# A change to a kernel

A Trainium2 kernel in Tile. Each change is traced through the code before it is run; then its result is given, and at the end why.

## The inputs

From the reference program:

~~~python
D_MODEL = 2048
BATCH = 1
SEQ = 256
DEPTH = 1
N_BRANCH = 4
BRANCH_W = 512
ML_HEADS = 4
ML_DQK = 64
ML_DV = 128
ML_CHUNK = 128
ML_CONV = 3
ATT_WINDOW = (128, 512, 2048)
ATT_DIL = (1, 4, 16)
ATT_NGROUP = 3
ATT_HEADS = 8
ATT_DH = 64
ATT_W = ATT_NGROUP * ATT_HEADS * ATT_DH
SG_CHUNK = 128
SG_GROUPS = 4
SG_DG = BRANCH_W // SG_GROUPS
POOL_WINDOWS = (2, 4, 8, 16)
POOL_DG = BRANCH_W // len(POOL_WINDOWS)
N_EGROUPS = 4
EXP_PER_GROUP = 8
N_EXPERTS = N_EGROUPS * EXP_PER_GROUP
TOP_K = 2
D_EXPERT = 512
MOE_BLOCK = 128
ALPHA = (2.0 * DEPTH) ** 0.25
BETA = (8.0 * DEPTH) ** -0.25
LN_EPS = 1e-5
NEG = -1e30
IN_SIZES = (ML_HEADS * ML_DQK, ML_HEADS * ML_DQK, ML_HEADS * ML_DV, ML_HEADS * ML_DV, 2 * 2 * ML_HEADS,
            ATT_W, ATT_W, ATT_W, BRANCH_W, BRANCH_W, BRANCH_W)
D_IN = sum(IN_SIZES)
IN_SPLITS = tuple(int(c) for c in np.cumsum(IN_SIZES)[:-1])
kernel_name = "hybrid_bidir_mlstm_dilattn_sgmlp_pool_hmoe"
_first_inputs = setup_inputs
~~~

The reference program's inputs, by name, type and shape:

~~~text
x: float32 [1, 256, 2048]
w_in: float32 [1, 2048, 7696]
ml_conv_w: float32 [1, 3, 512]
ml_gate_b: float32 [1, 2, 2, 4]
ml_norm_w: float32 [1, 512]
sg_ln_g: float32 [1, 512]
sg_ln_b: float32 [1, 512]
sg_w: float32 [1, 4, 128, 128]
sg_b: float32 [1, 4, 128]
pool_w: float32 [1, 4, 128, 128]
pool_scale: float32 [1, 512]
w_gate: float32 [1, 2048, 8192]
b_gate: float32 [1, 8192]
w_branch: float32 [1, 4, 512, 2048]
w_out: float32 [1, 2048, 2048]
ln1_g: float32 [1, 2048]
ln1_b: float32 [1, 2048]
w_router_group: float32 [1, 2048, 4]
b_router_group: float32 [1, 4]
w_router_expert: float32 [1, 2048, 32]
b_router_expert: float32 [1, 32]
w_exp_gate: float32 [1, 32, 2048, 512]
w_exp_up: float32 [1, 32, 2048, 512]
w_exp_down: float32 [1, 32, 512, 2048]
ln2_g: float32 [1, 2048]
ln2_b: float32 [1, 2048]
~~~

## The kernel

This version passes the check below. Parts that the changes do not touch are left out, as marked.

~~~python
from contextlib import ExitStack
from itertools import count
import concourse.bass as bass
import concourse.tile as tile
from concourse import mybir
from concourse.bass import ds
from concourse.masks import make_identity
from concourse._compat import with_exitstack
F32 = mybir.dt.float32
F32R = mybir.dt.float32r
I32 = mybir.dt.int32
BF = mybir.dt.bfloat16
AF = mybir.ActivationFunctionType
OP = mybir.AluOpType
AX = mybir.AxisListType.X
PSUM = bass.MemoryType.PSUM
P = 128
T = 256
D = 2048
KT = D // P
NB = 4
NE = 32
CAP = 64
DE = 512
ALPHA = 2.0 ** 0.25
EPS = 1e-5
NEG = -1e30
MQ, MV, MO, AQ, AK, AV, SU, SV, PP = 0, 512, 1024, 1552, 3088, 4624, 6160, 6672, 7184
KC = 2
RAWN, SPLN = 6, 3
IN_ORDER = [MQ, MV, MO, SU, SV, PP] + [c + 512 * g for c in (AV, AK, AQ) for g in range(3)]
MIXERS = 0, 2, 3, 1
RINGS, LATE, RESIDUAL = (5, 8, 3, 1, 1), 8, 3
TURN = (0, 5), (1, 8), (2, 3), (3, 1), (4, 1)
LAST = (0, 512), (512, 512), (1024, 512), (1536, 256), (1792, 256)
EARLY = 25, 40, 3
AHEAD = (0, 6, 12), (0, 6, 12), (0, 8), ()
START = 40
@with_exitstack
def kernel_body(ctx: ExitStack, tc: tile.TileContext, a, out):
    nc = tc.nc
    V, S, G, PE = nc.vector, nc.scalar, nc.gpsimd, nc.tensor
    def pool(name, bufs=1, **kw):
        return ctx.enter_context(tc.tile_pool(name=name, bufs=bufs, **kw))
    loads_in_order = ExitStack()
    loads_in_order.enter_context(tc.manual_schedule(engines={mybir.EngineType.SP}))
    glob = pool("glob")
# ... lines 48 to 50 left out
    splp = dense.enter_context(tc.tile_pool(name="splp", bufs=SPLN))
    rawp = dense.enter_context(tc.tile_pool(name="rawp", bufs=RAWN))
    bigm = dense.enter_context(tc.tile_pool(name="bigm", bufs=1))
    big = bigx.enter_context(tc.tile_pool(name="big", bufs=1))
    pacc = pool("pacc", 2, space=PSUM)
    psm = pool("psm", 4, space=PSUM)
    def big_tile(tag, dt, name):
        return big.tile([P, 4096], dt, tag=tag, name=name)
    def mid_tile(tag, dt, name):
        return bigm.tile([P, 12 * T if tag[-1] == "a" else 4 * T + 8], dt, tag=tag, name=name)
    def sm(name):
        return psm.tile([P, 512], F32, tag="sm", name=name)
    def acc2(name):
        return pacc.tile([P, 1024], F32, tag="acc", name=name)
    bg = []
    def tick():
        while bg:
            try:
                next(bg[0])
                return
            except StopIteration:
                bg.pop(0)
    def drain():
        while bg:
            tick()
    zeros = splp.tile([P, P], mybir.dt.bfloat16, tag="lo", name="zeros")
# ... lines 77 to 81 left out
    xl = big_tile("b2", F32R, "xl").rearrange("p (k t) -> p k t", k=KT)
    def split(hi, lo, src):
        S.activation(hi, src, AF.Copy)
        V.tensor_tensor(lo, src, hi.bitcast(F32), op=OP.subtract)
    def load_x(k0, n):
        r = rawp.tile([P, n, T], F32, tag="raw", name="xraw")
        nc.sync.dma_start(r, a["xT"].rearrange("(p k) t -> p k t", p=P)[:, k0:k0 + n])
        split(xh[:, k0:k0 + n], xl[:, k0:k0 + n], r)
    def load_split(view, k0, c0, xload=False):
        w = 512
        r = rawp.tile([P, KC, w], F32, tag="raw", name="wraw")
        h = splp.tile([P, KC, w], F32R, tag="hi", name="whi")
        l = splp.tile([P, KC, w], F32R, tag="lo", name="wlo")
# ... lines 95 to 100 left out
        if xload and k0 == KT - 2 * KC:
            started.append(G.tensor_copy(glob.tile([1, 1], F32, name="mark"), r[0:1, 0, 0:1]).ins)
# ... lines 103 to 121 left out
    def side_load(dst, src):
        with tc.issue_after(started[0]):
            nc.gpsimd.dma_start(dst, src)
    def next_block():
        while len(ready) < SPLN - 1:
            spec = next(blocks, None)
            if spec is None:
                break
            ready.append(load_split(*spec))
        return ready.pop(0)
    def dense_T(nk, rh, rl):
        ps = acc2("ps_t")
        for k0 in range(0, nk, KC):
# ... lines 135 to 144 left out
        return ps
    def dense_N(nk, rh, rl, between=None, halves=False):
        ps = [acc2("ps_n")]
        if halves:
# ... lines 149 to 174 left out
    ident = glob.tile([P, P], F32, name="ident")
    epsc = glob.tile([P, 1], F32, name="epsc")
    cols = glob.tile([P, 116], F32, name="cols")
# ... lines 178 to 181 left out
    wr = glob.tile([P, KT, 36], F32, tag="wr", name="wr")
    wrs = glob.tile([P, 2, 36], F32, name="wrs")
    g1k = glob.tile([P, KT], F32, name="g1k")
    b1k = glob.tile([P, KT], F32, name="b1k")
    rbias = glob.tile([1, 36], F32, name="rbias")
    def constants():
# ... lines 188 to 190 left out
        rows = rawp.tile([116, P], F32, tag="raw", name="rows")
# ... lines 192 to 201 left out
    def router_constants():
# ... lines 203 to 210 left out
        ones = rawp.tile([P, P], F32, tag="raw", name="ones")
        G.memset(ones, 1.0)
        wtmp = rawp.tile([P, KT, 36], F32, tag="raw", name="wtmp")
# ... lines 214 to 226 left out
    vap = pool_x.enter_context(tc.tile_pool(name="vap", bufs=1, side="right"))
    va = vap.tile([P, 3, 2, 512], F32, name="va")
    mixx = ExitStack()
    mix = mixx.enter_context(tc.tile_pool(name="mix", bufs=1, side="right"))
# ... lines 231 to 238 left out
    def conv_silu():
        for m in range(4):
            V.tensor_scalar(qk[:, m], qkp[:, m, 0:256], convw[:, m:m + 1], None, op0=OP.mult)
            for j in (1, 2):
                V.scalar_tensor_tensor(qk[:, m], qkp[:, m, j:j + 256], convw[:, 4 * j + m:4 * j + m + 1], qk[:, m],
                                       op0=OP.mult, op1=OP.add)
            yield
        S.activation(m5[:, 1032:2056], m5[:, 1032:2056], AF.Silu)
        V.tensor_scalar(m5[:, 1032:1544], m5[:, 1032:1544], 0.125, None, op0=OP.mult)
    NR = 64
    rt_ = lambda n: mix.tile([NR, T], F32, tag=n, name=n)
    gs = mix.tile([16, T], F32, name="gs")
    wgr = mix.tile([P, KT, 16], F32, name="wgr")
    wgs = mix.tile([P, KT, 48], F32R, name="wgs")
# ... lines 253 to 259 left out
        pg = sm("ps_gates")
# ... lines 261 to 267 left out
    acol = mix.tile([P, 2, NR], F32, name="acol")
    fcol = mix.tile([P, 2, NR], F32, name="fcol")
    def mlstm():
        zi, zf = rt_("zi"), rt_("zf")
        gb = mix.tile([NR, 2], F32, name="gb")
# ... lines 273 to 284 left out
        S.activation(e, e, AF.Exp, scale=-1.0)
        V.tensor_scalar(w, e, 1.0, None, op0=OP.add)
        yield
        S.activation(y, w, AF.Ln)
        V.tensor_scalar(w, w, 1.0, None, op0=OP.subtract)
        V.tensor_scalar(den, w, 0.0, None, op0=OP.is_equal)
        V.tensor_tensor(w, w, den, op=OP.add)
        yield
        V.tensor_tensor(y, y, den, op=OP.add)
        V.reciprocal(w, w)
        V.tensor_tensor(y, y, w, op=OP.mult)
        V.tensor_tensor(y, y, e, op=OP.mult)
        yield
        lf = den
        V.scalar_tensor_tensor(lf, zf, 0.0, y, op0=OP.min, op1=OP.subtract)
# ... lines 300 to 304 left out
        on = rt_("e")
        G.memset(on, 1.0)
        bc = rt_("w")
        V.tensor_tensor_scan(bc, on, fl2, 0.0, op0=OP.mult, op1=OP.add)
        aa = zi2
        V.tensor_tensor(aa, zi2, bc, op=OP.subtract)
        yield
        mm = rt_("y")
        V.tensor_tensor_scan(mm, aa, aa, 0.0, op0=OP.max, op1=OP.max)
        flr = rt_("fl2")
        V.tensor_tensor(flr, bc, mm, op=OP.add)
        S.activation(flr, flr, AF.Exp, scale=-1.0)
# ... lines 317 to 322 left out
        nm2 = mix.tile([P, T], F32R, name="nm2")
        twohot = mix.tile([P, NR], F32R, name="twohot")
# ... lines 325 to 333 left out
        stat = mix.tile([P, 8, 6], F32, name="stat")
        mv = mix.tile([P, 8, 2], F32, name="mv")
        sT, pT = {}, {}
        def weights(h, d):
            if d == 0:
# ... lines 339 to 343 left out
                sT[h] = mix.tile([P, 2, T], F32, tag="sT", name="sT", bufs=2)
# ... lines 345 to 348 left out
            for s in range(2):
                lo, hi = (s * P, T) if d == 0 else (0, (s + 1) * P)
                e1 = mix.tile([P, T], F32, tag="e1", name="e1", bufs=4)
# ... lines 352 to 359 left out
        def values(h, d):
# ... lines 361 to 368 left out
            for t in range(2):
                o = psn[:, t * 129:(t + 1) * 129]
                dn = mix.tile([P, 1], F32, tag="dn", name="dn", bufs=4)
# ... lines 372 to 389 left out
        rstd = mix.tile([P, 8], F32, name="rstd")
# ... lines 391 to 397 left out
        for h in range(4):
# ... lines 399 to 402 left out
            yt = mix.tile([P, T], F32, tag="yt", name="yt", bufs=2)
            V.scalar_tensor_tensor(yt, pt[:, :T], mlnw[:, h:h + 1], so[:, h], op0=OP.mult, op1=OP.mult)
            split(yh[:, 0, h], yl[:, 0, h], yt)
    sgw = mix.tile([P, 4, P], F32, name="sgw")
    sgr = {n: mix.tile([P, 512], F32, name=n) for n in ("sg_ln_g", "sg_ln_b", "sg_b")}
    def sg_constants():
        side_load(sgw, a["sg_wT"])
        for n, dst in sgr.items():
            r = rawp.tile([1, 512], F32, tag="raw", name="sgrow")
            side_load(r, a[n].rearrange("(o c) -> o c", o=1))
            G.partition_broadcast(dst, r)
            yield
    def spatial_gating():
        sstat = mix.tile([P, 2, 6], F32, name="sstat")
        smv = mix.tile([P, 2, 2], F32, name="smv")
        srs = mix.tile([P, 2], F32, name="srs")
# ... lines 419 to 429 left out
        for g in range(4):
# ... lines 431 to 433 left out
            yt = mix.tile([P, T], F32, tag="yt", name="yt", bufs=2)
# ... lines 435 to 439 left out
    pw = mix.tile([P, 4, P], F32, name="pw")
    pp = mix.tile([P, 4, 272], F32, name="pp")
    def pooling():
        ti = mix.tile([P, T], F32, name="ti")
        with tc.issue_after(started[0]):
            G.iota(ti, pattern=[[1, T]], base=0, channel_multiplier=0, allow_small_or_imprecise_dtypes=True)
        for g in range(4):
            h = 1 << g
            cnt = mix.tile([P, T], F32, tag="cnt", name="cnt")
            ct = mix.tile([P, T], F32, tag="ct", name="ct")
# ... lines 450 to 455 left out
            while w < 2 * h:
                n -= w
                nx = mix.tile([P, 272], F32, tag="win", name="win", bufs=2)
# ... lines 459 to 461 left out
            dd = mix.tile([P, T], F32, tag="ct", name="dd")
# ... lines 463 to 467 left out
            yt = mix.tile([P, T], F32, tag="yt", name="yt", bufs=2)
# ... lines 469 to 497 left out
    def v_rows(g, vT):
        for s in range(2):
            pt = sm("pt_v")
            for m in range(4):
                PE.transpose(pt[:, m * P:(m + 1) * P], vT[:, m, s * P:(s + 1) * P], ident)
            S.activation(va[:, g, s], pt, AF.Copy)
            yield
    for g in range(3):
        ps = dense_T(KT, xh, xl)
        vT = rawp.tile([P, 4, T], F32, tag="raw", name="vT")
# ... lines 508 to 513 left out
    att = attx.enter_context(tc.tile_pool(name="att", bufs=1, side="right", reuse_waits="tile"))
    jrow = att.tile([P, T], F32, name="jrow")
    nd = att.tile([P, 2, 512], F32, name="nd")
    icol = att.tile([P, 2], F32, name="icol")
    def distances():
# ... lines 519 to 527 left out
        for s in range(2):
            dist = att.tile([P, T], F32, tag="yta", name="dist", bufs=2)
# ... lines 530 to 534 left out
            dint = att.tile([P, P], I32, tag="dint", name="dint", bufs=2)
            V.tensor_copy(dint, dist[:, s * P:(s + 1) * P])
            for g, msk in ((1, 3), (2, 15)):
                o = nd[:, s, T + P * (g - 1):T + P * g]
                dm = att.tile([P, P], I32, tag="dint", name="dm", bufs=2)
                V.tensor_scalar(dm, dint, msk, None, op0=OP.bitwise_and)
                dmf = att.tile([P, P], F32, tag="sc", name="dmf", bufs=2)
# ... lines 542 to 548 left out
    qa, ka = (bigm.tile([P, 12, T], F32, tag=tag, name=nm) for tag, nm in (("m5a", "qa"), ("m6a", "ka")))
    q2 = [bigm.tile([P, 3, T], F32R, tag=tag, name="q2") for tag in ("m5b", "m6b")]
    k2 = att.tile([P, 2, 3, 2, T], F32R, name="k2")
# ... lines 552 to 561 left out
    def attention():
        sc, pT = {}, {}
        def parts(hp):
            S.activation(q2[0], qa[:, hp:12:4], AF.Copy)
            G.tensor_tensor(q2[1], qa[:, hp:12:4], q2[0].bitcast(F32), op=OP.subtract)
            for j in range(2):
                pr = slice(64 * j, 64 * j + 64)
                S.activation(k2[pr, 0, :, j], ka[pr, hp:12:4], AF.Copy)
                G.tensor_tensor(k2[pr, 1, :, j], ka[pr, hp:12:4], k2[pr, 0, :, j].bitcast(F32), op=OP.subtract)
        def scores(hp, s):
# ... lines 572 to 581 left out
            for j in range(2):
                slope = 2.0 ** (-(2 * hp + j + 1) / 3.0)
                t = att.tile([P, 512], F32, tag="sc", name="sc", bufs=2)
# ... lines 585 to 588 left out
                st = att.tile([P, 4], F32, tag="st", name="st", bufs=4)
# ... lines 590 to 594 left out
        def turn(hp, s, j):
            if s == 0:
                pT[hp, j] = att.tile([P, 2, 512], F32, tag="pT", name="pT", bufs=3)
            ptp = sm("pt_p")
            for b in range(4):
                PE.transpose(ptp[:, b * P:(b + 1) * P], sc[hp, s, j][:, b * P:(b + 1) * P], ident)
            S.activation(pT[hp, j][:, s], ptp, AF.Copy)
        def outputs(hp):
# ... lines 603 to 613 left out
            yt = att.tile([P, T], F32, tag="yta", name="yta", bufs=2)
# ... lines 615 to 632 left out
    rings, x1p, xk_p, ys_p, xe_p, hs_p, ex_p = [], [], [], [], [], [], []
    w1v = a["w_exp_gate"].rearrange("e (p k) f -> e p (k f)", p=P)
    w3v = a["w_exp_up"].rearrange("e (p k) f -> e p (k f)", p=P)
    w2v = a["w_exp_down"].rearrange("e (p k) c -> e p k c", p=P)
# ... lines 637 to 650 left out
    loads = list(expert_loads())
    loaded = {}
    used = [0]
    def places():
        turn = [i for i in TURN for i in [i[0]] * i[1]]
        slot = lambda i: rings[i].tile([P, 2048], F32, tag="er", name="er")
        for i in turn:
            yield slot(i)
        yield ys_p[0].tile([P, 2048], F32, tag="ys", name="er_ys")
        for s in range(2):
            yield x1p[0].tile([P, D], F32, tag=f"x1{s}", name="er_x1")
        while True:
            for i in turn:
                yield slot(i)
    place = places()
    issued = count()
    def prefetch():
        i, t = next(issued), next(place)
        src = loads[i]
        nc.sync.dma_start(t if len(src.shape) == 2 else t[:, :src.shape[1] * src.shape[2]].rearrange("p (k c) -> p k c", k=src.shape[1]), src)
        loaded[i] = t
    def eload():
        while used[0] not in loaded:
            prefetch()
        used[0] += 1
        return loaded.pop(used[0] - 1)
    def early():
        for i in range(EARLY[1]):
            if i >= EARLY[0] and (i - EARLY[0]) % EARLY[2] == 0:
                prefetch()
            yield
    def quarters(t):
        return [t[:, q * 4 * T:(q + 1) * 4 * T].rearrange("p (k t) -> p k t", k=4) for q in range(t.shape[1] // (4 * T))]
    bg.append(attention())
    gat = att
    for db in range(4):
        mer = gat.tile([P, 4 * T], F32, tag="mer", name="mer")
        for i, n in enumerate(MIXERS):
            ps = dense_T(KT, xh, xl)
            sig = gat.tile([P, 4 * T], F32, tag="sig", name="sig")
# ... lines 691 to 705 left out
        if db == 0:
            attx.close()
            pool_x.close()
            rings.append(pool("ring_e", RINGS[0], side="right", reuse_waits="tile"))
            gatx = ExitStack()
            gat = gatx.enter_context(tc.tile_pool(name="gat", bufs=1, side="right", reuse_waits="tile"))
# ... lines 712 to 715 left out
    bigx.close()
    x1p.append(pool("x1p", side="right", reuse_waits="tile"))
    rings.append(pool("ring_a", RINGS[1], side="right", reuse_waits="tile"))
    x1 = [x1p[0].tile([P, D], F32, tag=f"x1{s}", name="x1") for s in range(2)]
    def bcast_row(dst, src, row):
        nc.gpsimd.dma_start(row, src.rearrange("(o c) -> o c", o=1))
        G.partition_broadcast(dst, row)
    stat = glob.tile([P, 2, 5, 6], F32, name="lstat")
    def ln_stats(s):
        mv = glob.tile([P, 2], F32, tag="lmv", name="lmv", bufs=2)
        rs = glob.tile([P, 2], F32, tag="lrs", name="lrs", bufs=2)
        V.bn_aggr(mv, stat[:, s, 0:4])
        S.activation(rs[:, 0:1], mv[:, 1:2], AF.Sqrt, bias=epsc)
        V.reciprocal(rs[:, 0:1], rs[:, 0:1])
        V.scalar_tensor_tensor(rs[:, 1:2], mv[:, 0:1], -1.0, rs[:, 0:1], op0=OP.mult, op1=OP.mult)
        return mv, rs
    wrp = ExitStack()
    wrt = wrp.enter_context(tc.tile_pool(name="wrt", bufs=1))
    wr2 = wrt.tile([P, 12, 72], F32R, name="wr2")
    split(wr2[:, :, 0:36], wr2[:, :, 36:72], wr[:, 0:12])
    stack = glob.tile([72, 36], F32, name="stack")
    V.tensor_tensor(stack, ident[0:72, 0:36], ident[0:72, 36:72], op=OP.add)
    pl, pl2 = sm("ps_lg"), sm("ps_lg2")
    last = [None]
    def router_products(c):
        yield
        for j in range(0, 4, 2):
# ... lines 743 to 747 left out
            xt = rawp.tile([P, 2, 2, T], F32R, tag="raw", name="x1T")
# ... lines 749 to 755 left out
        if c == 2:
            S.activation(glob.tile([P, 1], F32, tag="warm", name="warm"), stat[:, 0, 2, 1:2], AF.Sqrt, bias=epsc, scale=0.0)
            lgt = rawp.tile([72, T], F32, tag="raw", name="lgt")
# ... lines 759 to 763 left out
    def last_router_products(s):
        pt = sm("pt_x1")
        for i in range(4):
            PE.transpose(pt[:, i * P:(i + 1) * P], x1[s][:, (12 + i) * P:(13 + i) * P], ident)
        xt = splp.tile([P, 512], F32, tag="lo", name="x1T")
        S.activation(xt, pt, AF.Copy)
        for i in range(4):
            last[0] = PE.matmul(pl[:, 36 * s:36 * s + 36], xt[:, i * P:(i + 1) * P], wr[:, 12 + i],
                                start=False, stop=(i == 3), skip_group_check=True)
    for c in range(4):
        cc = slice(512 * c, 512 * (c + 1))
# ... lines 775 to 787 left out
    dense.close()
    xe_p.append(pool("xep", reuse_waits="tile"))
    ys_p.append(pool("ysp", reuse_waits="tile"))
    rings.append(pool("ring_b", RINGS[2], reuse_waits="tile"))
    xk_p.append(pool("xkp", reuse_waits="tile"))
    hs_p.append(pool("hsp", reuse_waits="tile"))
    for i, n in enumerate(RINGS[3:]):
        rings.append(pool(f"ring_c{i}", n, reuse_waits="tile"))
    rt = pool("rt", 1, reuse_waits="tile")
    ex_p.append(pool("ex", 1, reuse_waits="tile"))
    iv = rt.tile([P, NE], F32, name="iv")
    i64 = rt.tile([P, CAP], F32, name="i64")
    onesb = rt.tile([P, P], BF, name="onesb")
    upper = rt.tile([P, P], BF, name="upper")
# ... lines 802 to 805 left out
    lg = rt.tile([P, 2, 36], F32, name="lg")
    for s in range(2):
        V.scalar_tensor_tensor(lg[:, s], pl[:, s * 36:(s + 1) * 36], rss[s][:, 0:1], wrs[:, 1], op0=OP.mult, op1=OP.add)
    xk = xk_p[0].tile([P, 2, KT, P], F32, name="xk")
# ... lines 810 to 813 left out
    r1 = lambda n: rt.tile([P, 2, 1], F32, name=n)
    def first_max(src, n, nm):
        mx, ix = r1("mx" + nm), r1("ix" + nm)
        eq = rt.tile([P, 2, n], F32, name="eq" + nm)
        V.tensor_reduce(mx, src, axis=AX, op=OP.max)
        for s in range(2):
            V.scalar_tensor_tensor(eq[:, s], src[:, s], mx[:, s], iv[:, :n], op0=OP.is_equal, op1=OP.mult)
        V.tensor_reduce(ix, eq, axis=AX, op=OP.min)
        return mx, ix
    wrf = wr.rearrange("p k c -> p (k c)")
# ... lines 824 to 826 left out
    products_in_order = ExitStack()
    products_in_order.enter_context(tc.manual_schedule(engines={mybir.EngineType.PE}))
    def keep_clock(t, n=1):
        n_ = t.shape[1] * t.shape[2]
        for i in range(n):
            PE.matmul(junk[0:n_], t.rearrange("p s e -> p (s e)"), wrf[:, 0:512], start=True, stop=True)
    keep_clock(lg, 2)
    gmx, gix = first_max(lg[:, :, 0:4], 4, "g")
    gneg = rt.tile([P, 2, 4], F32, name="gneg")
    for s in range(2):
        V.tensor_scalar(gneg[:, s], iv[:, :4], gix[:, s], NEG, op0=OP.not_equal, op1=OP.mult)
    le = rt.tile([P, 2, NE], F32, name="le")
# ... lines 839 to 842 left out
    oh1 = rt.tile([P, 2, NE], F32, name="oh1")
    V.tensor_tensor(oh1, iv[:, None, :].to_broadcast([P, 2, NE]), ix1.to_broadcast([P, 2, NE]), op=OP.is_equal)
    keep_clock(oh1)
    le2 = rt.tile([P, 2, NE], F32, name="le2")
# ... lines 847 to 849 left out
    asg = rt.tile([P, 2, NE], BF, name="asg")
# ... lines 851 to 856 left out
    pos = rt.tile([P, 2, NE], F32, name="pos")
    V.scalar_tensor_tensor(pos.rearrange("p s e -> p (s e)"), pp_[:, 0:64], 1.0, asg.rearrange("p s e -> p (s e)"),
                           op0=OP.add, op1=OP.mult)
    wts = rt.tile([P, 2, NE], F32, name="wts")
    cnt = rt.tile([1, NE + 1], I32, name="cnt")
    def route_weights():
        pe4 = rt.tile([P, 2, 4], F32, name="pe4")
# ... lines 864 to 866 left out
        V.tensor_reduce(psel, pe4, axis=AX, op=OP.add)
        V.reciprocal(psel, psel)
        ex, w1s, w2s = r1("ex"), r1("w1s"), r1("w2s")
        V.tensor_tensor(ex, mx2, mx1, op=OP.subtract)
        S.activation(ex, ex, AF.Exp)
        V.tensor_scalar(w1s, ex, 1.0, None, op0=OP.add)
        V.reciprocal(w1s, w1s)
        V.tensor_tensor(w2s, ex, w1s, op=OP.mult)
        V.tensor_tensor(w1s, w1s, psel, op=OP.mult)
        V.tensor_tensor(w2s, w2s, psel, op=OP.mult)
# ... lines 877 to 880 left out
        for s in range(2):
            PE.matmul(pc[:, 0:NE], onesb, asg[:, s], start=(s == 0), stop=(s == 1))
        V.tensor_copy(cnt[:, 0:NE], pc[0:1, 0:NE])
        V.tensor_reduce(cnt[:, NE:NE + 1], pc[0:1, 0:NE], axis=AX, op=OP.max)
    rows2, quarter = [], ex_p[0].tile([24, 4], F32, name="quarter")
    def load_rows():
        r = next(place)
        rows, hi = r[0:24, 0:512], r[0:24, 512:1024]
        for i in range(6):
            nc.gpsimd.dma_start(rows.rearrange("(c i) x -> i c x", i=6)[i],
                                a["ln2_b" if i % 2 else "ln2_g"].rearrange("(m c) -> m c", c=512))
        for j, k in enumerate(("ln1_g", "ln1_b")):
            nc.gpsimd.dma_start(r[24 + 4 * j:28 + 4 * j, 0:512], a[k].rearrange("(m c) -> m c", c=512))
        six = ident[0:24, 0:24].rearrange("p (c i) -> p c i", i=6)
        V.tensor_reduce(quarter, six, axis=AX, op=OP.add)
        sel = ex_p[0].tile([24, 1], F32, name="sel")
        V.tensor_reduce(sel, six[:, :, 2:4], axis=mybir.AxisListType.XY, op=OP.add)
        V.tensor_scalar(sel, sel, -1.0, None, op0=OP.mult)
        S.activation(hi.bitcast(F32R), rows, AF.Copy)
        rows2.append(glob.tile([24, 512], F32R, tag="wr", name="rows2"))
        V.scalar_tensor_tensor(rows2[0], hi, sel, rows, op0=OP.mult, op1=OP.add)
        return r[0:32, 0:512]
    def row(rows, i):
        pg = sm("ps_ln")
        n = rows.shape[0]
        PE.matmul(pg, ident[:n, i:i + 1].to_broadcast([n, P]), rows, start=True, stop=True)
        return pg
    g2 = []
    def ln2_scale():
        pgs = []
        for c in range(4):
            pgs.append(row(g2[0][0:4, 0:512], c))
            yield
        for c in range(4):
            S.activation(g2[0][:, 512 * c:512 * (c + 1)], pgs[c], AF.Copy)
        yield
    def residual(rows):
        for c in range(4):
            cc = slice(512 * c, 512 * (c + 1))
            pg = row(rows, 24 + c)
            for s in range(2):
                pr = sm("ps_r")
                V.scalar_tensor_tensor(pr.rearrange("p (q k) -> p q k", k=KT),
                                       xk[:, s, :, 32 * c:32 * (c + 1)].rearrange("p k q -> p q k"), ALPHA,
                                       pg.rearrange("p (q k) -> p q k", k=KT), op0=OP.mult, op1=OP.mult)
                V.tensor_tensor(acc[s][:, cc], acc[s][:, cc], pr, op=OP.add)
            yield
            pg = row(rows, 28 + c)
            for s in range(2):
                V.scalar_tensor_tensor(acc[s][:, cc], pg, ALPHA, acc[s][:, cc], op0=OP.mult, op1=OP.add)
            yield
    def affine(i, o, src, k):
        if i % 2:
            return S.activation(o, src, AF.Identity, bias=b1k[:, k:k + 1], scale=g1k[:, k:k + 1])
        return V.tensor_scalar(o, src, g1k[:, k:k + 1], b1k[:, k:k + 1], op0=OP.mult, op1=OP.add)
    def late_block(e, b):
        pcol = ex_p[0].tile([P, 2, 2], F32, tag="pcol", name="pcol")
        V.tensor_scalar(pcol[:, 0, :, None], pos[:, :, ds(e, 1)], float(b * CAP), None, op0=OP.subtract)
        V.tensor_copy(pcol[:, 1, :, None], wts[:, :, ds(e, 1)])
        hst = hs_p[0].tile([P, 2, DE], F32, tag="hs", name="hs_l")
        oh, ow = (hst[:, 1, o:o + 2 * CAP].rearrange("p (s c) -> p s c", s=2) for o in (4 * CAP, 6 * CAP))
        for s in range(2):
            V.tensor_scalar(oh[:, s], i64, pcol[:, 0, s:s + 1], None, op0=OP.is_equal)
            V.tensor_scalar(ow[:, s], oh[:, s], pcol[:, 1, s:s + 1], None, op0=OP.mult)
        xe = rings[2].tile([P, KT, CAP], F32, tag="er", name="xe_l")
        for k in range(0, KT, 8):
            pd = sm("ps_dl")
            for j in range(8):
                for s in range(2):
                    PE.matmul(pd[:, j * CAP:(j + 1) * CAP], xk[:, s, k + j], oh[:, s], start=(s == 0), stop=(s == 1))
            for j in range(8):
                affine(k // 8, xe[:, k + j], pd[:, j * CAP:(j + 1) * CAP], k + j)
        gu = acc2("gu_l")
        for wv, o0 in ((w1v, 0), (w3v, 512)):
            for k0 in range(0, KT, 2):
                wt = rings[2].tile([P, 1024], F32, tag="er", name="er_l")
                nc.scalar.dma_start(wt, wv[ds(e, 1), :, k0 * DE:(k0 + 2) * DE].rearrange("e p f -> (e p) f"))
                for k in range(2):
                    PE.matmul(gu[:CAP, o0:o0 + 512], xe[:, k0 + k], wt[:, k * DE:(k + 1) * DE],
                              start=(k0 + k == 0), stop=(k0 + k == KT - 1))
        hs = hst[:, 0]
        S.activation(hs[:CAP], gu[:CAP, 0:512], AF.Silu)
        V.tensor_tensor(hs[:CAP], hs[:CAP], gu[:CAP, 512:1024], op=OP.mult)
        hsk = hs[:CAP].rearrange("p (f k) -> p k f", k=4)
        pt = sm("pt_l")
        for k in range(4):
            PE.transpose(pt[:, k * CAP:(k + 1) * CAP], hsk[:, k], ident[:CAP, :CAP])
        hT = hst[:, 1, :4 * CAP].rearrange("p (k c) -> p k c", k=4)
        V.tensor_copy(hT.rearrange("p k c -> p (k c)"), pt[:, :4 * CAP])
        pt = sm("pt_l2")
        for s in range(2):
            PE.transpose(pt[:CAP, s * P:(s + 1) * P], ow[:, s], ident)
        cb = ex_p[0].tile([P, 2 * P], F32, tag="cb", name="cb_l")
        V.tensor_copy(cb[:CAP], pt[:CAP, :2 * P])
        for hf in range(2):
            py = acc2("py_l")
            for k in range(4):
                wt = rings[2].tile([P, 1024], F32, tag="er", name="er_l")
                nc.scalar.dma_start(wt, w2v[ds(e, 1), :, k, hf * 1024:(hf + 1) * 1024].rearrange("e p c -> (e p) c"))
                for c in range(2):
                    PE.matmul(py[:CAP, c * 512:(c + 1) * 512], hT[:, k], wt[:, c * 512:(c + 1) * 512],
                              start=(k == 0), stop=(k == 3))
            ys = rings[2].tile([P, 1024], F32, tag="er", name="ys_l")
            V.tensor_copy(ys[:CAP], py[:CAP])
            for s in range(2):
                for c in range(2):
                    pc = sm("ps_cl")
                    PE.matmul(pc, cb[:CAP, s * P:(s + 1) * P], ys[:CAP, c * 512:(c + 1) * 512], start=True, stop=True)
                    o = acc[s][:, hf * 1024 + c * 512:hf * 1024 + (c + 1) * 512]
                    V.tensor_tensor(o, o, pc, op=OP.add)
    def dispatch(p):
        oh = ex_p[0].tile([P, 2, 2, CAP], F32, tag="oh", name="oh", bufs=2)
        eg = slice(2 * p, 2 * p + 2)
        V.tensor_tensor(oh, i64[:, None, None, :].to_broadcast([P, 2, 2, CAP]),
                        pos[:, :, eg, None].to_broadcast([P, 2, 2, CAP]), op=OP.is_equal)
        xe = xe_p[0].tile([P, KT, 2, CAP], F32, tag="xe", name="xe")
        return xe, oh
    lastxe = [None, None]
    def dispatch_part(p, k):
        xe, oh = keep[p]
        pd = sm("ps_d")
        for j in range(4):
            for s in range(2):
                PE.matmul(pd[:, j * P:(j + 1) * P], xk[:, s, k + j], oh[:, s].rearrange("p e c -> p (e c)"),
                          start=(s == 0), stop=(s == 1))
        for j in range(4):
            lastxe[k // 4 % 2] = affine(k // 4, xe[:, k + j].rearrange("p e c -> p (e c)"), pd[:, j * P:(j + 1) * P], k + j)
    def gate_up(p, beside):
        gu = acc2("gu")
        for i, o0 in enumerate((0, 512)):
            for k0 in range(0, KT, 2):
                for f in beside.get(8 * i + k0 // 2, ()):
                    f()
                xe = keep[p][0]
                if k0 % 4 == 0:
                    wt = [eload() for j in range(2)]
                for k in range(k0, k0 + 2):
                    for j in range(2):
                        PE.matmul(gu[64 * j:64 * j + 64, o0:o0 + 512], xe[:, k, j],
                                  wt[j][:, k % 4 * DE:(k % 4 + 1) * DE], start=(k == 0), stop=(k == KT - 1))
        hst = hs_p[0].tile([P, 2, DE], F32, tag="hs", name="hs")
        hs = hst[:, 0]
        S.activation(hs, gu[:, 0:512], AF.Silu)
        V.tensor_tensor(hs, hs, gu[:, 512:1024], op=OP.mult)
        return hst
    def turn_hidden(hst):
        hT = hst[:, 1].rearrange("p (k c) -> p k c", k=4)
        hsk = hst[:, 0].rearrange("p (f k) -> p k f", k=4)
        pt = sm("pt_hs")
        for k in range(4):
            PE.transpose(pt[:, k * P:(k + 1) * P], hsk[:, k], ident)
        S.activation(hT.rearrange("p k c -> p (k c)"), pt, AF.Copy)
        return hT
    def turn_places(p):
# ... lines 1035 to 1042 left out
        cb = ex_p[0].tile([P, 2 * P], F32R, tag="cb", name="cb")
        V.tensor_copy(cb, pt[:, :2 * P])
        ws = ex_p[0].tile([P, 1], F32, tag="ws", name="ws", bufs=2)
        for j in range(2):
            V.tensor_copy(ws[64 * j:64 * j + 64], pt[64 * j:64 * j + 64, 2 * P + j:2 * P + j + 1])
        return cb, ws
    def weighed(src, ws, t):
        yh, yl = t[:, 0, 0:src.shape[1]], t[:, 1, 0:src.shape[1]]
        S.activation(yh, src, AF.Copy, scale=ws)
        V.scalar_tensor_tensor(yl, src, ws, yh.bitcast(F32), op0=OP.mult, op1=OP.subtract)
        return yh, yl
    def scale_last(c, w):
        for s in range(2):
            o = acc[s][:, c:c + w]
            V.tensor_tensor(o, o, g2[0][:, c:c + w], op=OP.mult)
    def combine(c, ys, cb, w=512, first=False, last=False):
        pcs = []
        for s in range(2):
            pcs.append(sm("ps_c")[:, 0:w])
            for i in range(2):
                PE.matmul(pcs[s], cb[:, s * P:(s + 1) * P], ys[i], start=(i == 0), stop=(i == 1))
        for s in range(2):
            o = acc[s][:, c:c + w]
            if first:
                V.tensor_copy(o, pcs[s])
            else:
                V.tensor_tensor(o, o, pcs[s], op=OP.add)
            if last:
                V.bn_stats(stat[:, s, LAST.index((c, w))], o)
        if last and (c, w) != LAST[-1]:
            scale_last(c, w)
    def down(hT):
        py = [acc2("py") for hf in range(2)]
        for k in range(4):
            wt = [eload() for j in range(2)]
            for c in range(4):
                for j in range(2):
                    PE.matmul(py[c // 2][64 * j:64 * j + 64, c % 2 * 512:(c % 2 + 1) * 512], hT[:, k, 64 * j:64 * j + 64],
                              wt[j][:, c * 512:(c + 1) * 512], start=(k == 0), stop=(k == 3))
        return [py[c // 2][:, c % 2 * 512:(c % 2 + 1) * 512] for c in range(4)]
    def down_last(hT, cb, ws):
        before = None
        for i, (c, w) in enumerate(LAST):
            py = acc2("py")
            wt = [eload() for j in range(2)]
            for k in range(4):
                for j in range(2):
                    PE.matmul(py[64 * j:64 * j + 64, 0:w], hT[:, k, 64 * j:64 * j + 64],
                              wt[j][:, k * w:(k + 1) * w], start=(k == 0), stop=(k == 3))
            if before is not None:
                combine(*before, last=True)
            before = c, weighed(py[:, 0:w], ws, ys[:, i % 2]), cb, w
        combine(*before, last=True)
    NP = NE // 2
    keep = {}
    keep[0] = dispatch(0)
    pending = []
    def later(f):
        def g():
            with tc.issue_after(lastxe[0].ins), tc.issue_after(lastxe[1].ins):
                f()
        return g
    def finish():
        combine(*pending.pop(0))
    def late_places():
        while pending:
            finish()
        with tc.If(most > CAP):
            with tc.For_i(0, NE) as e:
                n = nc.values_load(cnt[0:1, ds(e, 1)], min_val=0, max_val=T)
                for b in range(1, T // CAP):
                    with tc.If(n > b * CAP):
                        late_block(e, b)
    acc = ys = None
    for p in range(NP):
        if p == LATE:
            most = nc.values_load(cnt[0:1, NE:NE + 1], min_val=0, max_val=T)
        last = p == NP - 1
        if p == LATE + 2:
            late_places()
        beside = {i: [finish] for i in range(1, 1 + len(pending))} if p else {i: [lambda k=k: dispatch_part(0, k) for k in ks]
                                                       for i, ks in ((0, (0, 4)), (2, (8,)), (4, (12,)))}
        if p == 0:
            beside[6] = [later(route_weights)]
        if p == RESIDUAL:
            res = residual(load_rows())
            beside |= {i: [lambda: next(res)] for i in range(4, 12)}
        if p == NP - 2:
            g2.append(next(place))
            nc.gpsimd.dma_start(g2[0][0:4, 0:512], a["ln2_g"].rearrange("(m c) -> m c", c=512))
            scale2 = ln2_scale()
            beside |= {i: [lambda: next(scale2)] for i in range(4, 9)}
        hst = gate_up(p, beside)
        if last:
            S.activation(glob.tile([P, 1], F32, tag="warm", name="warm2"), hst[:, 0, 0:1], AF.Sqrt, bias=epsc, scale=0.0)
            cb, ws = turn_places(p)
            junk = sm("junk2")
            xef = keep[p][0].rearrange("p k e c -> p (k e c)")
# ... lines 1141 to 1148 left out
        cb, ws = turn_places(p)
        dispatch_part(p + 1, 8)
        py = down(hT)
        if p == 0:
            ys = ys_p[0].tile([P, 2, 2, 512], F32R, tag="ys", name="ys")
            acc = [x1p[0].tile([P, D], F32, tag=f"x1{s}", name="acc") for s in range(2)]
# ... lines 1155 to 1160 left out
    lmv = ex_p[0].tile([P, 2, 2], F32, name="lmv")
    lrs = ex_p[0].tile([P, 2], F32, name="lrs")
    lnb = ex_p[0].tile([P, 2], F32, name="lnb")
    col = ex_p[0].tile([P, 2, 4, 6], F32R, name="col")
    G.memset(col.bitcast(F32), 1.0)
    G.memset(col[:, :, :, 5].bitcast(F32), 0.0)
    ctx.enter_context(tc.manual_schedule(engines={mybir.EngineType.DVE, mybir.EngineType.SP}))
    for s in range(2):
        V.bn_aggr(lmv[:, s], stat[:, s])
    S.activation(lrs, lmv[:, :, 1], AF.Sqrt, bias=epsc)
    scale_last(*LAST[-1])
    V.reciprocal(lrs, lrs)
    V.scalar_tensor_tensor(lnb, lmv[:, :, 0], -1.0, lrs, op0=OP.mult, op1=OP.mult)
    for i in (0, 2):
        V.tensor_copy(col[:, :, :, i], lnb[:, :, None].to_broadcast([P, 2, 4]))
    V.tensor_tensor(col[:, :, :, 4], lnb[:, :, None].to_broadcast([P, 2, 4]), col[:, :, :, 0].bitcast(F32), op=OP.subtract)
    pt = sm("pt_col")
    for s in range(2):
        PE.transpose(pt[:24, s * P:(s + 1) * P], col[:, s].rearrange("p c i -> p (c i)").bitcast(F32), ident)
    lhs = hs_p[0].tile([24, 4, 2 * P], F32R, tag="hs", name="lhs")
# ... lines 1181 to 1185 left out
    for i in range(8):
        c, s = divmod(i, 2)
        cc = slice(512 * c, 512 * (c + 1))
        pg = sm("ps_b")
        PE.matmul(pg, lhs[:, c, s * P:(s + 1) * P], rows2[0], start=True, stop=True)
        o = acc[s][:, cc]
        V.scalar_tensor_tensor(o, o, lrs[:, s:s + 1], pg, op0=OP.mult, op1=OP.add)
        nc.sync.dma_start(out[s * P:(s + 1) * P, cc], o)
_SAME = ["w_in", "ml_conv_w", "ml_gate_b", "ml_norm_w", "sg_ln_g", "sg_ln_b", "sg_b", "pool_w", "pool_scale", "w_gate",
         "b_gate", "w_branch", "w_out", "ln1_g", "ln1_b", "w_router_group", "b_router_group", "w_router_expert",
         "b_router_expert", "w_exp_gate", "w_exp_up", "w_exp_down", "ln2_g", "ln2_b"]
def _layout(inputs):
    import numpy as _np
    arr = {n: _np.asarray(inputs[n])[0] for n in _SAME}
    arr["sg_b"] = arr["sg_b"].reshape(-1)
    x = _np.asarray(inputs["x"])[0]
    arr["x"] = x
    arr["xT"] = x.T
    arr["sg_wT"] = _np.asarray(inputs["sg_w"])[0].transpose(2, 0, 1)
    return {n: _np.ascontiguousarray(v) for n, v in arr.items()}
def kernel(**inputs):
# ... lines 1207 to 1213 left out
    for name, v in _layout(inputs).items():
        arrays[f"in_{name}_dram"] = v
        args[name] = nc.dram_tensor(f"in_{name}_dram", v.shape, _mybir.dt.from_np(v.dtype), kind="ExternalInput").ap()
    out = nc.dram_tensor("out_0_dram", (T, D), F32, kind="ExternalOutput").ap()
# ... lines 1218 to 1222 left out
~~~

## The check

Each version is built for the chip and then run in the instruction-level simulator with its race detector on. The run must end, and the outputs must be finite and agree with the reference within bounds. A version can fail by a data race, a semaphore race, a deadlock, NaN or inf, wrong values, a read of memory that it has not written, or a refusal by the build. The simulator fills memory that was never written with NaN and refuses most reads of bytes that still belong to an earlier tile. Tile gives a tile its slot at its first write; tiles of one tag take their slots in the order in which the code first writes them, while other ready work may be reordered; a deadlock over slots is found when the kernel is built.

## Change 1, to the kernel above

~~~diff
--- before.py
+++ after.py
@@ -179,7 +179,7 @@
     mlnw = cols[:, 64:68]
     plsc = cols[:, 68:72]
     convw = cols[:, 72:84]
-    wr = glob.tile([P, KT, 36], F32, tag="wr", name="wr")
+    wr = glob.tile([P, KT, 36], F32, name="wr")
     wrs = glob.tile([P, 2, 36], F32, name="wrs")
     g1k = glob.tile([P, KT], F32, name="g1k")
     b1k = glob.tile([P, KT], F32, name="b1k")
@@ -882,42 +882,49 @@
             PE.matmul(pc[:, 0:NE], onesb, asg[:, s], start=(s == 0), stop=(s == 1))
         V.tensor_copy(cnt[:, 0:NE], pc[0:1, 0:NE])
         V.tensor_reduce(cnt[:, NE:NE + 1], pc[0:1, 0:NE], axis=AX, op=OP.max)
-    rows2, quarter = [], ex_p[0].tile([24, 4], F32, name="quarter")
-    def load_rows():
-        r = next(place)
-        rows, hi = r[0:24, 0:512], r[0:24, 512:1024]
-        for i in range(6):
-            nc.gpsimd.dma_start(rows.rearrange("(c i) x -> i c x", i=6)[i],
-                                a["ln2_b" if i % 2 else "ln2_g"].rearrange("(m c) -> m c", c=512))
-        for j, k in enumerate(("ln1_g", "ln1_b")):
-            nc.gpsimd.dma_start(r[24 + 4 * j:28 + 4 * j, 0:512], a[k].rearrange("(m c) -> m c", c=512))
+    lnrow = wrf[0:36, 0:512]
+    rows2 = wrf[0:24, 0:512]
+    for i in range(6):
+        nc.gpsimd.dma_start(rows2.rearrange("(c i) x -> i c x", i=6)[i],
+                            a["ln2_b" if i % 2 else "ln2_g"].rearrange("(m c) -> m c", c=512))
+    for j, k in enumerate(("ln1_g", "ln1_b", "ln2_g")):
+        nc.gpsimd.dma_start(lnrow[24 + 4 * j:28 + 4 * j], a[k].rearrange("(m c) -> m c", c=512))
+    quarter = ex_p[0].tile([24, 4], F32, name="quarter")
+    sel = ex_p[0].tile([24, 1], F32, name="sel")
+    def ln_row(r):
+        pg = sm("ps_ln")
+        PE.matmul(pg, ident[:36, 24 + r:25 + r].to_broadcast([36, P]), lnrow, start=True, stop=True)
+        return pg
+    g2, rr, og = [], [], []
+    def ln2_rows():
+        pgs = []
+        for c in range(4):
+            pgs.append(ln_row(8 + c))
+            yield
+        while len(loads) - 1 not in loaded:
+            prefetch()
+        g2.append(next(place))
+        rr.append(next(place)[0:24].bitcast(F32R))
+        og.extend([next(place), next(place)])
+        for c in range(4):
+            S.activation(g2[0][:, 512 * c:512 * (c + 1)], pgs[c], AF.Copy)
         six = ident[0:24, 0:24].rearrange("p (c i) -> p c i", i=6)
         V.tensor_reduce(quarter, six, axis=AX, op=OP.add)
-        sel = ex_p[0].tile([24, 1], F32, name="sel")
         V.tensor_reduce(sel, six[:, :, 2:4], axis=mybir.AxisListType.XY, op=OP.add)
         V.tensor_scalar(sel, sel, -1.0, None, op0=OP.mult)
-        S.activation(hi.bitcast(F32R), rows, AF.Copy)
-        rows2.append(glob.tile([24, 512], F32R, tag="wr", name="rows2"))
-        V.scalar_tensor_tensor(rows2[0], hi, sel, rows, op0=OP.mult, op1=OP.add)
-        return r[0:32, 0:512]
-    def row(rows, i):
-        pg = sm("ps_ln")
-        n = rows.shape[0]
-        PE.matmul(pg, ident[:n, i:i + 1].to_broadcast([n, P]), rows, start=True, stop=True)
-        return pg
-    g2 = []
-    def ln2_scale():
-        pgs = []
-        for c in range(4):
-            pgs.append(row(g2[0][0:4, 0:512], c))
-            yield
-        for c in range(4):
-            S.activation(g2[0][:, 512 * c:512 * (c + 1)], pgs[c], AF.Copy)
-        yield
-    def residual(rows):
+        S.activation(rr[0][:, 512:1024], rows2, AF.Copy)
+        V.scalar_tensor_tensor(rr[0][:, 0:512], rr[0][:, 512:1024].bitcast(F32), sel, rows2, op0=OP.mult, op1=OP.add)
+        yield
+    def scaled(c, w, stats=False):
+        for s in range(2):
+            o = acc[s][:, c:c + w]
+            if stats:
+                V.bn_stats(stat[:, s, LAST.index((c, w))], o)
+            V.tensor_tensor(og[s][:, c:c + w], o, g2[0][:, c:c + w], op=OP.mult)
+    def residual():
         for c in range(4):
             cc = slice(512 * c, 512 * (c + 1))
-            pg = row(rows, 24 + c)
+            pg = ln_row(c)
             for s in range(2):
                 pr = sm("ps_r")
                 V.scalar_tensor_tensor(pr.rearrange("p (q k) -> p q k", k=KT),
@@ -925,7 +932,7 @@
                                        pg.rearrange("p (q k) -> p q k", k=KT), op0=OP.mult, op1=OP.mult)
                 V.tensor_tensor(acc[s][:, cc], acc[s][:, cc], pr, op=OP.add)
             yield
-            pg = row(rows, 28 + c)
+            pg = ln_row(4 + c)
             for s in range(2):
                 V.scalar_tensor_tensor(acc[s][:, cc], pg, ALPHA, acc[s][:, cc], op0=OP.mult, op1=OP.add)
             yield
@@ -954,7 +961,7 @@
         for wv, o0 in ((w1v, 0), (w3v, 512)):
             for k0 in range(0, KT, 2):
                 wt = rings[2].tile([P, 1024], F32, tag="er", name="er_l")
-                nc.scalar.dma_start(wt, wv[ds(e, 1), :, k0 * DE:(k0 + 2) * DE].rearrange("e p f -> (e p) f"))
+                nc.sync.dma_start(wt, wv[ds(e, 1), :, k0 * DE:(k0 + 2) * DE].rearrange("e p f -> (e p) f"))
                 for k in range(2):
                     PE.matmul(gu[:CAP, o0:o0 + 512], xe[:, k0 + k], wt[:, k * DE:(k + 1) * DE],
                               start=(k0 + k == 0), stop=(k0 + k == KT - 1))
@@ -970,13 +977,13 @@
         pt = sm("pt_l2")
         for s in range(2):
             PE.transpose(pt[:CAP, s * P:(s + 1) * P], ow[:, s], ident)
-        cb = ex_p[0].tile([P, 2 * P], F32, tag="cb", name="cb_l")
+        cb = rings[0].tile([P, 2 * P], F32, tag="er", name="cb_l")
         V.tensor_copy(cb[:CAP], pt[:CAP, :2 * P])
         for hf in range(2):
             py = acc2("py_l")
             for k in range(4):
                 wt = rings[2].tile([P, 1024], F32, tag="er", name="er_l")
-                nc.scalar.dma_start(wt, w2v[ds(e, 1), :, k, hf * 1024:(hf + 1) * 1024].rearrange("e p c -> (e p) c"))
+                nc.sync.dma_start(wt, w2v[ds(e, 1), :, k, hf * 1024:(hf + 1) * 1024].rearrange("e p c -> (e p) c"))
                 for c in range(2):
                     PE.matmul(py[:CAP, c * 512:(c + 1) * 512], hT[:, k], wt[:, c * 512:(c + 1) * 512],
                               start=(k == 0), stop=(k == 3))
@@ -1051,10 +1058,6 @@
         S.activation(yh, src, AF.Copy, scale=ws)
         V.scalar_tensor_tensor(yl, src, ws, yh.bitcast(F32), op0=OP.mult, op1=OP.subtract)
         return yh, yl
-    def scale_last(c, w):
-        for s in range(2):
-            o = acc[s][:, c:c + w]
-            V.tensor_tensor(o, o, g2[0][:, c:c + w], op=OP.mult)
     def combine(c, ys, cb, w=512, first=False, last=False):
         pcs = []
         for s in range(2):
@@ -1070,7 +1073,7 @@
             if last:
                 V.bn_stats(stat[:, s, LAST.index((c, w))], o)
         if last and (c, w) != LAST[-1]:
-            scale_last(c, w)
+            scaled(c, w)
     def down(hT):
         py = [acc2("py") for hf in range(2)]
         for k in range(4):
@@ -1080,7 +1083,17 @@
                     PE.matmul(py[c // 2][64 * j:64 * j + 64, c % 2 * 512:(c % 2 + 1) * 512], hT[:, k, 64 * j:64 * j + 64],
                               wt[j][:, c * 512:(c + 1) * 512], start=(k == 0), stop=(k == 3))
         return [py[c // 2][:, c % 2 * 512:(c % 2 + 1) * 512] for c in range(4)]
+    def late_places():
+        with tc.If(most > CAP):
+            with tc.For_i(0, NE) as e:
+                n = nc.values_load(cnt[0:1, ds(e, 1)], min_val=0, max_val=T)
+                for b in range(1, T // CAP):
+                    with tc.If(n > b * CAP):
+                        late_block(e, b)
+            for c, w in LAST[:-2]:
+                scaled(c, w, True)
     def down_last(hT, cb, ws):
+        products_in_order.enter_context(tc.manual_schedule(engines={mybir.EngineType.DVE}))
         before = None
         for i, (c, w) in enumerate(LAST):
             py = acc2("py")
@@ -1089,9 +1102,12 @@
                 for j in range(2):
                     PE.matmul(py[64 * j:64 * j + 64, 0:w], hT[:, k, 64 * j:64 * j + 64],
                               wt[j][:, k * w:(k + 1) * w], start=(k == 0), stop=(k == 3))
+            if i == len(LAST) - 1:
+                late_places()
+            y = weighed(py[:, 0:w], ws, ys[:, i % 2])
             if before is not None:
                 combine(*before, last=True)
-            before = c, weighed(py[:, 0:w], ws, ys[:, i % 2]), cb, w
+            before = c, y, cb, w
         combine(*before, last=True)
     NP = NE // 2
     keep = {}
@@ -1104,34 +1120,21 @@
         return g
     def finish():
         combine(*pending.pop(0))
-    def late_places():
-        while pending:
-            finish()
-        with tc.If(most > CAP):
-            with tc.For_i(0, NE) as e:
-                n = nc.values_load(cnt[0:1, ds(e, 1)], min_val=0, max_val=T)
-                for b in range(1, T // CAP):
-                    with tc.If(n > b * CAP):
-                        late_block(e, b)
     acc = ys = None
     for p in range(NP):
         if p == LATE:
             most = nc.values_load(cnt[0:1, NE:NE + 1], min_val=0, max_val=T)
         last = p == NP - 1
-        if p == LATE + 2:
-            late_places()
         beside = {i: [finish] for i in range(1, 1 + len(pending))} if p else {i: [lambda k=k: dispatch_part(0, k) for k in ks]
                                                        for i, ks in ((0, (0, 4)), (2, (8,)), (4, (12,)))}
         if p == 0:
             beside[6] = [later(route_weights)]
         if p == RESIDUAL:
-            res = residual(load_rows())
+            res = residual()
             beside |= {i: [lambda: next(res)] for i in range(4, 12)}
-        if p == NP - 2:
-            g2.append(next(place))
-            nc.gpsimd.dma_start(g2[0][0:4, 0:512], a["ln2_g"].rearrange("(m c) -> m c", c=512))
-            scale2 = ln2_scale()
-            beside |= {i: [lambda: next(scale2)] for i in range(4, 9)}
+        if last:
+            rows = ln2_rows()
+            beside |= {i: [lambda: next(rows)] for i in (4, 5, 6, 7, 10)}
         hst = gate_up(p, beside)
         if last:
             S.activation(glob.tile([P, 1], F32, tag="warm", name="warm2"), hst[:, 0, 0:1], AF.Sqrt, bias=epsc, scale=0.0)
@@ -1164,11 +1167,11 @@
     col = ex_p[0].tile([P, 2, 4, 6], F32R, name="col")
     G.memset(col.bitcast(F32), 1.0)
     G.memset(col[:, :, :, 5].bitcast(F32), 0.0)
-    ctx.enter_context(tc.manual_schedule(engines={mybir.EngineType.DVE, mybir.EngineType.SP}))
+    ctx.enter_context(tc.manual_schedule(engines={mybir.EngineType.SP}))
     for s in range(2):
         V.bn_aggr(lmv[:, s], stat[:, s])
     S.activation(lrs, lmv[:, :, 1], AF.Sqrt, bias=epsc)
-    scale_last(*LAST[-1])
+    scaled(*LAST[-1])
     V.reciprocal(lrs, lrs)
     V.scalar_tensor_tensor(lnb, lmv[:, :, 0], -1.0, lrs, op0=OP.mult, op1=OP.mult)
     for i in (0, 2):
@@ -1187,8 +1190,8 @@
         c, s = divmod(i, 2)
         cc = slice(512 * c, 512 * (c + 1))
         pg = sm("ps_b")
-        PE.matmul(pg, lhs[:, c, s * P:(s + 1) * P], rows2[0], start=True, stop=True)
-        o = acc[s][:, cc]
+        PE.matmul(pg, lhs[:, c, s * P:(s + 1) * P], rr[0][:, 0:512], start=True, stop=True)
+        o = og[s][:, cc]
         V.scalar_tensor_tensor(o, o, lrs[:, s:s + 1], pg, op0=OP.mult, op1=OP.add)
         nc.sync.dma_start(out[s * P:(s + 1) * P, cc], o)
 _SAME = ["w_in", "ml_conv_w", "ml_gate_b", "ml_norm_w", "sg_ln_g", "sg_ln_b", "sg_b", "pool_w", "pool_scale", "w_gate",
~~~

### Trace

1. The hunks in order.
- H1: `wr` loses `tag="wr"`. The default tag is again "wr".
- H2: `load_rows` and `row` go. Nine gpsimd DMAs write the LayerNorm rows into `wrf[0:36, 0:512]`, the bytes of `wr`. New names: `ln_row`, `ln2_rows` (takes `g2`, `rr`, `og[0..1]` from `place`), `scaled`.
- H3: `residual` calls `ln_row(c)` and `ln_row(4 + c)`.
- H4: `late_block` weight loads move from the ACT queue to the SP queue; `cb_l` moves from tag "cb" of `ex_p[0]` to tag "er" of `rings[0]`.
- H5: `scale_last` becomes `scaled`, which writes `og`, not `acc`.
- H6: `late_places` moves into `down_last` at i = 4, loses its `finish()` loop and gains a rescale; DVE goes under `manual_schedule`; `weighed` now precedes `combine`. Touches tag "acc" (2 slots), "sm" (4), "hs" (1), "pcol" (1), "er".
- H7: main loop: `ln2_rows` runs beside the last `gate_up` at steps 4, 5, 6, 7, 10.
- H8: the tail uses `rr[0][:, 0:512]` and `og`.

2. Overwriting `wr`. `wrf` is [128, 16·36 = 576] fp32, so `[0:36, 0:512]` lies inside. The earlier readers on the printed lines are `split(wr2..., wr[:, 0:12])`, `last_router_products` and `keep_clock(lg, 2)`, `keep_clock(oh1)`. All touch the same tile and are traced before the DMAs, so Tile orders the writes after them. Any later `keep_clock` yields only `junk`. The DMAs write rows 0–23 (i = 0: rows 0, 6, 12, 18; i = 5: rows 5, 11, 17, 23), then 24–27, 28–31, 32–35. All 36 rows are finite, so the zero weights of the selector multiply no NaN. Source and destination are both F32, nothing casts. Closed.

3. `ln_row` indices. The column is 24 + r. `residual`: r = 0..3 picks rows 24..27 (ln1_g), r = 4..7 picks 28..31 (ln1_b). `ln2_rows`: r = 8..11 picks 32..35 (ln2_g). Both operands start at partition 0 with K = 36, output N = 512 fp32, one bank. The mapping equals the old one.

4. `ln2_rows` by hand at p = 15. Steps 4–7 each take one "sm" slot: four `pgs` live, the whole pool of 4. The `finish` calls sit at steps 1..len(pending); the lines that fill `pending` are left out. With four entries, step 4's `finish` is replaced by `|=`, a point that needs the unseen lines 1141–1160 and is not judged. Step 10 copies the four `pgs` out and frees them; `gate_up` takes no "sm" tile between steps 7 and 10. Five `next(rows)` calls meet five yields.

5. Ring slots at step 10. A turn holds 5+8+3+1+1 = 18 slots. At step 10 (i = 1, k0 = 4) gate loads (8) and two up loads are taken; 6 up loads and 10 `down_last` loads remain, 16 in all, all prefetched at once. Then four more places are taken: 20 requests against 18 slots. The last ones reuse slots of the pair in use and of the first remaining up loads. `g2` is first written by ACT at step 10; `og` is first written only in `scaled`, after all up matmuls. Those readers are PE matmuls on `xe` that need nothing from `g2`, `rr` or `og`. No cycle is shown here; which ring each lands in depends on `len(loads)`, which is left out.

6. The moved `late_places()`, tag "hs". `hs_p` is `pool("hsp", reuse_waits="tile")`, bufs = 1. `gate_up` writes `hst` under tag "hs"; `turn_hidden` returns `hT = hst[:, 1]`. In `down_last` the last readers of `hT` are the matmuls of i = 4, traced just before `late_places()`. So `hs_l` can have the slot after them, provided the `hT` passed is that view. The tail's `lhs` follows the block. Closed on the printed lines.

7. Tag "acc", two slots. i = 0: `py` A, weighed. i = 1: B. i = 2: A. i = 3: B, weighed at i = 3 before `combine`. i = 4: A is written by the matmuls, then `late_places()` runs, and `weighed(py[:, 0:w], ...)` reads A afterwards. Inside the block one slot is free. `gu_l` takes it and is last read by `V.tensor_tensor(hs[:CAP], ...)`. `py_l` for hf = 0 follows, is read by `V.tensor_copy(ys[:CAP], py[:CAP])`, then hf = 1. One slot suffices in sequence.

8. Tag "cb". The live `cb` of pair 15 is read by two `combine` calls after the block, which explains the move. Is a `rings[0]` slot free? Its 5 slots can hold loads (all consumed by i = 4's matmuls) or up to four of `g2`, `rr`, `og[0]`, `og[1]`. At least one is free.

9. `rings[2]`, three slots. `late_block` holds `xe_l` through all 16 gate/up loads and needs one more for `wt`; in the down half it needs `wt`, then `ys_l`. Two free slots are required. `g2`, `rr`, `og` are four consecutive places that stay live to the tail, across the block. If they cover two or three of the ring-2 positions (13, 14, 15 of a turn), the block cannot get its tiles. Position: the old `load_rows` and `g2` places are gone, so loads take places 0..len−1. With 16 loads per pair and 18 for the last, len = 15·16 + 18 = 258; `eload` calls confirm it: 16 in `gate_up` minus none (4 k0 groups × 2 halves × 2 = 16) must be recounted. k0 % 4 == 0 holds for k0 = 0, 4, 8, 12: 4 × 2 experts × 2 halves = 16. `down` takes 8, `down_last` 10.

10. Correction of steps 5 and 9. A pair takes 24 loads, the last 26: len = 15·24 + 26 = 386. At step 10, 8 gate and 2 up loads are taken, 6 + 10 = 16 remain, so step 5's count stands. The new places are 386..389. The first 21 are special; (386 − 21) mod 18 = 365 − 360 = 5. Positions 5–8 are `rings[1]`. Rings 0 and 2 are wholly free in the block. `g2` (386) reuses the slot of place 368, the pair read at steps 8–9; `rr` 369; `og` 370 and 371, read at steps 10–11. No slot cycle.

11. Values. At the block, chunks 0–2 are combined and scaled. The block adds to all of `acc`, which `scaled` no longer alters; `LAST[:-2]` redoes stats and `og` for chunks 0–2; chunks 3 and 4 follow with stats. `og` chunk 4 is written by `scaled(*LAST[-1])`. Every `og` column is written before the tail reads it.

12. `rr`. ACT writes `[:, 512:1024]` as F32R, DVE writes `[:, 0:512]` as F32R; both SBUF inputs start at partition 0. The matmul reads only those 24 rows.

13. Remaining risk. The `tc.If` now opens inside manual schedules of PE and DVE, after `products_in_order` gains a second entry; where that stack closes is left out. SP-queue DMAs with `ds(e, 1)` come after all prefetches, so nothing queued behind blocks them.

14. Weighing. No printed line shows a fault. The riskiest new access is the four long-lived places across the conditional block, closed by position 5 of the turn in `places()`. Possible only: a build refusal or slot deadlock around the block. The forecast is a pass.

Verdict before the run: it passes the check (chance of passing: 62 in 100).

### Result

The version deadlocked.

~~~text
DeadlockException: Deadlock detected!
Tile gu_l_14970 (needed by I-14883, BassTileConditionalBlock from kernel.py::1087) is waiting for a slot of tag 'acc' of pool 'pacc' (bufs=2); only 1 of that tag's slots is held (by py_14874), but this control-flow block can't start until as many are free as its body uses.
If the tiles on a line above must be live at the same time, raise bufs= for their tag or give some of them another tag.
  line 1221, in kernel: with _tile.TileContext(nc, schedule_with_timeline_sim=True) as tc:
~~~

## Trying a fix

The conditional block cannot start because its body uses both slots of tag "acc" in pool "pacc", for the `gu_l` and `py_l` tiles, while one slot is still held by `py_14874`. That `py` belongs to i = 4: its matmuls fill it, `late_places()` follows, and only then does `weighed(py[:, 0:w], ws, ys[:, i % 2])` read it. Change 1 placed the call between those two. The other slot is free, since i = 3 weighed its `py` already. One repair is to end the last use of `py` before the block. Weighing first does so and writes `ys[:, 0]`, whose i = 2 values were combined at i = 3. Moving the block above the i = 4 matmuls would leave `hT` live and hold the only "hs" slot.

~~~diff
--- before.py
+++ after.py
@@ -1103,7 +1103,7 @@
                     PE.matmul(py[64 * j:64 * j + 64, 0:w], hT[:, k, 64 * j:64 * j + 64],
                               wt[j][:, k * w:(k + 1) * w], start=(k == 0), stop=(k == 3))
+            y = weighed(py[:, 0:w], ws, ys[:, i % 2])
             if i == len(LAST) - 1:
                 late_places()
-            y = weighed(py[:, 0:w], ws, ys[:, i % 2])
             if before is not None:
                 combine(*before, last=True)
~~~

Both "acc" slots are released before the block, and the weighed pair survives in `ys`, which the block never writes. On whole-block counts, "hs" is free after the i = 4 matmuls, the three `rings[2]` slots hold only consumed loads, and the four long-lived places lie in `rings[1]`. "sm" is free if `junk2` has its last use in the left-out lines before `down_last`. The remaining risk is a second fault hidden by this one, around the manually ordered DVE or those lines. Chance of passing: 82 in 100.

The patched version passed the check.

The run confirms that weighing before the block removes the refusal and that no second fault shows in the check; the patched version was not run on a chip. The patch cures the fault and gives up no part of the change, only a place after the block for the last `weighed`. The forecast's condition on `junk2` rests on left-out lines, and no message names "sm". Another place, untried, is after the loop and before the last `combine`, with `scaled` redone for `LAST[:-1]`.

## Why change 1 failed

The deciding rule comes from the message: a control-flow block cannot start until as many of a tag are free as its body uses. Where the order is fixed, as here by `manual_schedule` on DVE, a tile written before the block and read after it holds its slot throughout. Before the change the block stood at the top of trip `LATE + 2`, ahead of `gate_up`, when the previous trip's `py` tiles had likely been read, in lines that are left out.

On a chip. The build stops while the instructions are being ordered, so no program exists and nothing reaches a chip.

The trace in hindsight. Step 7 found the place and closed it wrongly. It noted that `weighed` "reads A afterwards", then concluded "One slot suffices in sequence." It assumed without checking that one free slot used in sequence is enough for the tiles inside `tc.If`, as in straight-line code. Step 14 therefore ranked the ring places above this.

Step 9's "Two free slots are required" rests on the same assumption. By the message's rule `rings[2]` likely needs all three, which step 10 shows free. Step 8 counted for `cb_l` in the same tile-by-tile way. The message does not give the block's need in `rings[0]`, but step 10 shows that ring wholly free, and the patched version passed with `cb_l` there.

Step 9's 258 was wrong, and step 10 corrected it. The trace named no second fault, and the run showed none.

To carry over. When a control-flow block (`tc.If` or `tc.For_i`) is added or moved, list for each pool tag its body uses the tiles written before the block and read after it. Compare the slots left free with what the whole body uses, not with its tile-by-tile need.
